# A change to a kernel

A Trainium2 kernel in raw Bass. Each change is traced through the code before it is run; then its result is given, and at the end why.

## The inputs

From the reference program:

~~~python
D_MODEL = 1024
BATCH = 1
SEQ = 1024
DEPTH = 1
CTX_LEN = 256
GRID_W = 64
D_MIX = D_MODEL
W_A = D_MIX // 4
W_B = D_MIX // 4
W_C = D_MIX // 4
W_D = D_MIX - W_A - W_B - W_C
MLSTM_HEADS = 4
MLSTM_HD = W_A // MLSTM_HEADS
MLSTM_CHUNK = 64
SGU_GROUPS = 4
SGU_GD = W_B // SGU_GROUPS
SGU_CHUNK = 128
CONV_WIDTH = 31
CONV_PAD = CONV_WIDTH // 2
S5_P = 16
S5_GROUPS = W_D // S5_P
S5_N = 64
D_FF = -(-8 * D_MODEL // (3 * 256)) * 256
ALPHA = (2 * DEPTH) ** 0.25
BETA = (8 * DEPTH) ** -0.25
LN_EPS = 1e-5
OFF_B = 4 * W_A + 4 * MLSTM_HEADS
OFF_C = OFF_B + 2 * W_B
OFF_D = OFF_C + 2 * W_C
P_IN = OFF_D + W_D
_first_inputs = first_inputs
_narrow_inputs = first_inputs
EPS = 1e-6
CONV_WIDTH_2 = 4
MIX_WIDTH = 2 * D_MODEL
ATT_HEAD_DIM = 64
ATT_WIDTH = MIX_WIDTH // 4
ATT_HEADS = ATT_WIDTH // ATT_HEAD_DIM
Q_BLOCK = 128
SSD_HEAD_DIM = 64
SSD_WIDTH = MIX_WIDTH // 2
SSD_HEADS = SSD_WIDTH // SSD_HEAD_DIM
SSD_GROUPS = 2
SSD_STATE = 128
SSD_CHUNK = 128
DT_MIN = 0.001
def setup_inputs(seed=0):
    out = dict(first_inputs(seed))
    for name, value in second_inputs(seed + 1).items():
        if name != "x":
            out[name + "_2"] = value
    return out
def setup_inputs(seed=0):
    import zlib
    import numpy as np
    out = dict(_drawn_inputs(seed))
    spreads = {}
    factors = {'s5_glu_b': 8.0,
     'norm_g_2': 6.458,
     'q_norm_g_2': 8.0,
     'k_norm_g_2': 8.0,
     'forget_b_2': 8.0,
     'ssd_conv_b_2': 64.0,
     'ssd_dt_bias_2': 2.919,
     'ssd_d_2': 200.0,
     'ssd_norm_g_2': 47.361,
     'lru_conv_b_2': 8.0,
     'lru_w_a_2': 6.585,
     'lru_b_a_2': 200.0,
     'lru_w_x_2': 3.319,
     'lru_b_x_2': 64.0}
    for name, (base, spread) in spreads.items():
        noise = np.random.default_rng([zlib.crc32(name.encode()), seed]).standard_normal(out[name].shape)
        drawn = base * np.exp(spread * noise) if base else spread * noise
        out[name] = jnp.asarray(drawn.astype(out[name].dtype))
    for name, factor in factors.items():
        out[name] = (out[name] * factor).astype(out[name].dtype)
    return out
~~~

## The kernel

This version passes the check below. Parts that the changes do not touch are left out, as marked.

~~~python
import math
from contextlib import ExitStack, contextmanager
import concourse.bass as bass
from concourse import mybir
P = 128
F32 = mybir.dt.float32
ALU = mybir.AluOpType
ACT = mybir.ActivationFunctionType
AX = mybir.AxisListType.X
PSB = 512
D = 1024
KT = D // P
T = 1024
NT = T // P
HALF = 512
TC = 256
# ... lines 17 to 49 left out
MIX_W = 2 * D
MT = MIX_W // P
# ... lines 52 to 61 left out
    def view(self, at, *shape, parts=P):
        n = math.prod(shape)
        assert at + n <= self.size, (at, shape)
        if at < X0:
            assert at + n <= X0
            v = self.t[0:parts, at:at + n]
        else:
            v = self.work[0:parts, at - X0:at - X0 + n]
        if len(shape) == 2:
            v = v.rearrange("p (a b) -> p a b", b=shape[1])
        elif len(shape) == 3:
            v = v.rearrange("p (a b c) -> p a b c", b=shape[1], c=shape[2])
        return v
# ... lines 75 to 97 left out
BASE = 2048
assert M_SMALL + 384 <= BASE
TILE8 = KT * T
H0 = BASE
X0 = H0 + TILE8
C0 = X0 + TILE8
Z0 = C0 + KT * TC
# ... lines 105 to 161 left out
def rounded(nc, S, name, at, *shape):
    return nc.alloc_sbuf_tensor_at(name, [P, *shape], FR, offset=S.base + 4 * at)
def psum(nc, ctx, name, *shape):
    return ctx.enter_context(nc.psum_tensor(name, [P, *shape], F32))
def col(S, name, i=0, n=1, parts=slice(0, P)):
# ... lines 167 to 170 left out
def stage_constants(nc, I, S):
    with memory(S) as ctx:
        s = semaphores(nc, S, ctx, "c", "memset masks rows x0 x1 cin turned x_out h_out cols silu dve")
        m = semaphores(nc, S, ctx, "ca", "w0 w1 w2 w3 w4 w5 w6 w7 done rowc rowd turned zero pick")
        A = S.arena
# ... lines 176 to 183 left out
        B = 4
        ps = psum(nc, ctx, "c_turn", B, PSB)
# ... lines 186 to 199 left out
        with block_of(nc, S) as block:
# ... lines 201 to 271 left out
            def _(pe):
# ... lines 273 to 301 left out
                for p, pack in enumerate(PACKS):
                    k = sum(n for _, n in pack)
                    pe.transpose(ps[:, p, 0:k], rows[0:k, p, :], S.ident[0:k, 0:k]).then_inc(s.turned, 1)
# ... lines 305 to 321 left out
            def _(dve):
# ... lines 323 to 336 left out
                for p, pack in enumerate(PACKS):
                    k = sum(n for _, n in pack)
                    dve.wait_ge(s.turned, N_TURNS + p + 1)
                    nc.vector.tensor_copy(S.cols[:, at:at + k], ps[:, p, 0:k]).then_inc(s.cols, 1)
# ... lines 341 to 374 left out
def stage_mlstm(nc, I, S):
    A = S.arena
# ... lines 377 to 383 left out
    W = A.view(z, 4, 4 * P)
# ... lines 385 to 395 left out
    part = (slice(0, 64), slice(64, 128))
    order = [NT, NT + 1] + list(range(NT))
# ... lines 398 to 403 left out
    with memory(S) as ctx:
        s = semaphores(nc, S, ctx, "ml", "kt ktc vs st stc rows dd m0 m1 scores w ahead states intra inter scaled sum dve"
# ... lines 406 to 409 left out
        with block_of(nc, S) as block:
            @block.tensor
            def _(pe):
# ... lines 413 to 422 left out
                def out(i):
# ... lines 424 to 434 left out
                    if i:
                        pe.wait_ge(s.sum, i)
# ... lines 437 to 555 left out
            def _(dve):
# ... lines 557 to 577 left out
                def combine(i):
# ... lines 579 to 581 left out
                    nc.vector.tensor_tensor(v, v, pI[:, :, 0:4 * V1], ALU.add).then_inc(s.sum, 1)
                def divide(r):
# ... lines 584 to 586 left out
                    dve.wait_ge(s.sum, 2 * r + 2)
# ... lines 588 to 659 left out
    A = S.arena
# ... lines 661 to 674 left out
    V.T = [A.view(SV0, S5G, P), A.view(X0 + V.N_CA, S5G, P)]
# ... lines 676 to 689 left out
def stage_front(nc, I, S):
    V = s5_views(S)
    A = S.arena
    DT, NS = 2 * KT, S5CC + S5C
    w = I["w_in"].rearrange("l (k p) n -> p (l k) n", p=P)
    tiles = [8, 9, 10, 11, 6, 7, 4, 5, 2, 3, 0, 1]
# ... lines 696 to 764 left out
    with memory(S) as ctx:
# ... lines 766 to 778 left out
        cut = [slice(0, HALF), slice(HALF, T)]
        gated_bank = lambda q: pt[:, :] if q == 2 else pa[:, q % 3, :]
        with block_of(nc, S) as block:
            @block.sync
            def _(sp):
# ... lines 784 to 787 left out
                sp.dma_start(ring[1], w[:, :, first[tiles[1]]:first[tiles[1]] + P]).then_inc(loaded[1], 16)
# ... lines 789 to 836 left out
            def _(pe):
# ... lines 838 to 927 left out
                def gate_sums():
                    pe.wait_ge(q.lf, 1)
                    for d in range(2):
                        heads = slice(4 * d, 4 * d + 4)
                        for some, own, before in ((range(NT), S.t_le if d == 0 else S.t_ge, d == 0),
                                                  (range(NT, N), S.t_gt if d == 0 else S.t_lt, d == 1)):
                            a, e = some[0], some[-1] + 1
                            mm = pe.matmul(b_sum[:, a:e, heads], own, lf[:, a:e, heads], start=True, stop=False,
                                           skip_group_check=True)
# ... lines 937 to 1015 left out
            def _(act):
                act.dma_start(ring[0], w[:, :, first[tiles[0]]:first[tiles[0]] + P]).then_inc(loaded[0], 16)
# ... lines 1018 to 1020 left out
                for n in range(2, 4):
                    act.dma_start(ring[n], w[:, :, first[tiles[n]]:first[tiles[n]] + P]).then_inc(loaded[n], 16)
# ... lines 1023 to 1095 left out
            def _(dve):
# ... lines 1097 to 1286 left out
                def gate_logs():
# ... lines 1288 to 1298 left out
                    nc.vector.tensor_tensor(lf, fg, gx, ALU.subtract).then_inc(q.lf, 1)
                    dve.wait_ge(q.sums, 1)
                    for d in range(2):
                        heads = slice(4 * d, 4 * d + 4)
                        nc.vector.tensor_tensor(S.a[:, 0:NT, heads], kinds[:, 0:NT, d, 0, :], b_sum[:, 0:NT, heads],
                                                ALU.subtract).then_inc(q.a, 1)
# ... lines 1305 to 1385 left out
def stage_s5(nc, I, S):
    V = s5_views(S)
    A = S.arena
# ... lines 1389 to 1411 left out
    with memory(S) as ctx:
        s = semaphores(nc, S, ctx, "s6", "back back2 gw dve v read out gelu turned2 ys table glu sig zeros m_hi m_lo")
# ... lines 1414 to 1418 left out
        with block_of(nc, S) as block:
            @block.sync
            def _(sp):
# ... lines 1422 to 1429 left out
                sp.dma_start(wv1, S.spill[:, V.N_CA:V.N_CA + 4 * T].rearrange("p (r n) -> p r n", r=2)[:, :, T:2 * T])\
                    .then_inc(s.back, 16)
# ... lines 1432 to 1443 left out
            def _(pe):
# ... lines 1445 to 1462 left out
                def inputs(n):
                    if n >= 4:
                        pe.wait_ge(s.read, n - 3)
                    if n == KT:
                        pe.wait_ge(s.back, 16)
# ... lines 1468 to 1556 left out
            def _(dve):
# ... lines 1558 to 1598 left out
                for d in range(2):
                    dve.wait_ge(s.m_hi, d + 1)
                    nc.vector.tensor_tensor(M_parts[0:8, 4 * d + 2:4 * d + 4, :], S.M[d].rearrange("p (a b) -> p a b", b=HALF),
                                            f32(M_parts[0:8, 4 * d:4 * d + 2, :]), ALU.subtract).then_inc(s.m_lo, 1)
# ... lines 1603 to 1631 left out
THREE = ((0, 0), (0, 1), (1, 0))
# ... lines 1633 to 1640 left out
def product_order():
    order = [(1, 0)]
# ... lines 1643 to 1662 left out
def stage_back(nc, I, S):
# ... lines 1664 to 1684 left out
    w_part = [rounded(nc, S, f"b{i}_part", w0 + 2816 * i, 2, KT * P) for i in range(2)]
# ... lines 1686 to 1704 left out
    cut = [slice(0, HALF), slice(HALF, T)]
# ... lines 1706 to 1737 left out
    with ExitStack() as ctx:
# ... lines 1739 to 1760 left out
        with nc.Block() as block:
            @block.sync
            def _(sp):
# ... lines 1764 to 1856 left out
                for j in range(4 * PAIRS):
# ... lines 1858 to 1864 left out
                    if j == PAIRS - 2:
                        for i in range(2):
                            sp.wait_ge(stored2[i], 16 * PAIRS)
                        sp.dma_start(r[:, 0:HK, cut[0]], kept_r[:, 0:HK, cut[0]]).then_inc(s.back, 16)
                    if j == PAIRS:
                        sp.wait_ge(s.hid_lo, FT)
                        sp.wait_ge(s.back, 16)
                        sp.dma_start(r[:, HK:, cut[0]], kept_r[:, HK:, cut[0]]).then_inc(s.back, 16)
# ... lines 1873 to 1876 left out
            def _(pool):
# ... lines 1878 to 1906 left out
                def sum_2(p):
# ... lines 1908 to 1910 left out
                    pool.tensor_tensor(sums_w[:, 1, :, :], sums_w[:, 0, :, :], a11(p), ALU.subtract).then_inc(s.sw, 1)
                def sum_3(p):
                    if p:
                        pool.wait_ge(s.lo, split(7, p - 1))
                    pool.tensor_tensor(sums_w[:, 2, :, :], a11(p), up(p, 0), ALU.subtract).then_inc(s.sw, 1)
                def sum_4(p):
# ... lines 1917 to 1919 left out
                    pool.tensor_tensor(sums_w[:, 3, :, :], a12(p), sums_w[:, 1, :, :], ALU.subtract).then_inc(s.sw, 1)
# ... lines 1921 to 1946 left out
            def _(pe):
# ... lines 1948 to 1960 left out
                def variance_in(g):
                    bank = pn[:, 0 if g == 5 else 1, :]
# ... lines 1963 to 1965 left out
                    pe.matmul(bank, S.ones, acc_b, start=False, stop=True).then_inc(s.var, 1)
                def variance_of(g, bank=1):
                    pe.wait_ge(s.acc, VAR_ACC[g] + 7)
                    pe.matmul(pn[:, bank, :], S.ones, acc, start=True, stop=True).then_inc(s.var, 1)
# ... lines 1970 to 1989 left out
                def product(n, middle=None):
# ... lines 1991 to 2014 left out
                    bank, moving = bank_of(kind, p), t_part[kind]
                    opens = kind in (1, 6, 5)
                    for k in range(HK):
# ... lines 2018 to 2020 left out
                        for j, (a, b) in enumerate(THREE):
                            mm = pe.matmul(bank, ring[n % 4][a][:, k, :], moving[:, b, k, :],
                                           start=(opens and k == 0 and j == 0), stop=(k == HK - 1 and j == 2),
                                           skip_group_check=not opens)
# ... lines 2025 to 2066 left out
                pe.wait_ge(s.last, 3)
# ... lines 2068 to 2078 left out
            def _(act):
                def y_hi(half, k):
                    nc.scalar.activation(y_part[half][:, 0, k, :], S.yT[:, k, cut[half]], ACT.Copy).then_inc(s.y_hi, 1)
                def hi(n):
# ... lines 2083 to 2085 left out
                    nc.scalar.activation(w_part[n % 2][:, 0, :], w_raw[:, n % 2, 0:KT * P], ACT.Copy).then_inc(s.hi, 1)
# ... lines 2087 to 2121 left out
                def hi_out(j):
# ... lines 2123 to 2134 left out
                    nc.scalar.activation(halves_of(w_part[j % 2][:, 0, :]), raw_out(j), ACT.Copy).then_inc(s.hi, 1)
# ... lines 2136 to 2196 left out
                def x(half, k):
                    if half == 0:
                        act.wait_ge(s.back, 16 * (k // HK + 1))
# ... lines 2200 to 2328 left out
            def _(dve):
                def y_lo(half, k):
                    dve.wait_ge(s.y_hi, KT * half + k + 1)
                    nc.vector.tensor_tensor(y_part[half][:, 1, k, :], S.yT[:, k, cut[half]],
                                            f32(y_part[half][:, 0, k, :]), ALU.subtract).then_inc(s.y_lo, 1)
                def lo(n, j):
                    dve.wait_ge(s.hi, n + 1)
                    nc.vector.tensor_tensor(w_part[j % 2][:, 1, :], w_raw[:, j % 2, 0:KT * P], f32(w_part[j % 2][:, 0, :]),
                                            ALU.subtract).then_inc(s.lo, 1)
                def lo_product(n):
                    kind, p = products[n]
                    dve.wait_ge(s.hi, FROM_A + n + 1)
                    nc.vector.tensor_tensor(ring[n % 4][1][:, :, :], raw_of(kind, p), f32(ring[n % 4][0][:, :, :]),
                                            ALU.subtract).then_inc(s.lo, 1)
                def lo_out(j):
                    dve.wait_ge(s.hi, FROM_B + j + 1)
                    nc.vector.tensor_tensor(halves_of(w_part[j % 2][:, 1, :]), raw_out(j),
                                            f32(halves_of(w_part[j % 2][:, 0, :])), ALU.subtract).then_inc(s.lo, 1)
# ... lines 2347 to 2359 left out
                def add_last(k):
                    dve.wait_ge(s.out, 3 * KT + k + 1)
                    if k > 1:
                        dve.wait_ge(s.last, k - 1)
                    else:
                        dve.wait_ge(s.sa1, 16 * 6)
                    nc.vector.tensor_tensor(acc_last, r[:, 0, cut[1]] if k == 1 else acc_last, r[:, k, cut[1]], ALU.add)\
                        .then_inc(s.last, 1)
# ... lines 2368 to 2388 left out
                def root(g, bank=1, eps=LN_EPS):
                    dve.wait_ge(s.var, VAR_MM[g + 1])
                    nc.vector.tensor_scalar(rs, pn[:, bank, :], 1.0 / D, eps, ALU.mult, ALU.add).then_inc(s.root, 1)
# ... lines 2392 to 2408 left out
                def h_lo(k):
                    kind, i = (1 if k < HK else 2), k % HK
                    dve.wait_ge(s.h_hi, k + 1)
                    nc.vector.tensor_tensor(t_part[kind][:, 1, i, :], t_raw[kind][:, i, :], f32(t_part[kind][:, 0, i, :]),
                                            ALU.subtract).then_inc(s.h_lo, 1)
# ... lines 2414 to 2430 left out
                def t_rest(kind, i):
                    dve.wait_ge(s.thi, T_ACT.index(kind) * HK + i + 1)
                    nc.vector.tensor_tensor(t_part[kind][:, 1, i, :], t_raw[kind][:, i, :], f32(t_part[kind][:, 0, i, :]),
                                            ALU.subtract).then_inc(s.tlo, 1)
# ... lines 2435 to 2463 left out
                def hid_lo(half, q):
                    for i in range(2):
                        k = 2 * q + i
                        dve.wait_ge(s.hid_hi, FT * half + k + 1)
                        nc.vector.tensor_tensor(hid_part[k][:, 1, :], staged(half, q)[:, i, :], f32(hid_part[k][:, 0, :]),
                                                ALU.subtract).then_inc(s.hid_lo, 1)
# ... lines 2470 to 2475 left out
                def rest(half, k):
                    dve.wait_ge(s.hh, KT * half + k + 1)
                    nc.vector.scalar_tensor_tensor(out=S.h2(1, k, half * HALF, HALF), in0=r[:, k, cut[half]],
                                                   scalar=col(S, "norm_g_2", k), in1=f32(S.h2(0, k, half * HALF, HALF)),
                                                   op0=ALU.mult, op1=ALU.subtract).then_inc(s.rest, 1)
# ... lines 2481 to 2621 left out
QK0 = Z0
# ... lines 2623 to 2627 left out
class Pieces:
# ... lines 2629 to 2631 left out
        self.part = rounded(nc, S, f"{name}_part", at + 2 * cap, slots, 2, cap)
# ... lines 2633 to 2635 left out
    def part_of(self, n, which, kt, cols):
        return self.part[:, n % self.slots, which, 0:kt * cols].rearrange("p (k c) -> p k c", c=cols)
# ... lines 2638 to 2643 left out
    A = S.arena
# ... lines 2645 to 2649 left out
class SsdProjection:
    QN, N_SC, N, CAP = 256, 12, 20, 1088
    def __init__(self, nc, I, S, ctx, ps, pt, raw, raw_taken, slot_taken, small_free, stored):
        self.nc, self.I, self.S, self.ps, self.pt, self.raw = nc, I, S, ps, pt, raw
        self.raw_taken, self.slot_taken, self.small_free, self.stored = raw_taken, slot_taken, small_free, stored
        A = S.arena
# ... lines 2656 to 2664 left out
        self.parts = [rounded(nc, S, f"sj_part{i}", at, 2, self.CAP) for i, at in enumerate(places)]
        S.ss_ident = rounded(nc, S, "ss_ident", YY0 + 2048, P)
        S.ss_early = rounded(nc, S, "ss_early", YY0 + 2048 + 128, P)
        self.R = A.view(XC0, SSD_H, P)
        self.quarters = [3, 0, 1, 2]
# ... lines 2670 to 2678 left out
    def part_of(self, n, which, kt, cols):
        return self.part(n)[:, which, 0:kt * cols].rearrange("p (k c) -> p k c", c=cols)
# ... lines 2681 to 2695 left out
    def lo(self, dve, n):
        s = self.s
        dve.wait_ge(s.hi, n + 1)
        self.nc.vector.tensor_tensor(self.part(n)[:, 1, 0:self.used(n)], self.raw[n % 2][:, 0:self.used(n)],
                                     self.part(n)[:, 0, 0:self.used(n)].bitcast(F32), ALU.subtract).then_inc(s.lo, 1)
# ... lines 2701 to 2723 left out
        s, S, u = self.s, self.S, self.unit(n, h)
# ... lines 2725 to 2727 left out
        part = [self.part_of(n, a, KT, P) for a in range(2)]
# ... lines 2729 to 2739 left out
    def tensor(self, pe, ready):
        s, S, ps, pt = self.s, self.S, self.ps, self.pt
# ... lines 2742 to 2832 left out
        s, S, V = self.s, self.S, self.V
# ... lines 2834 to 2841 left out
        nc, S, s, V = self.nc, self.S, self.s, self.V
# ... lines 2843 to 2881 left out
def stage_lru(nc, I, S):
    A = S.arena
    w = I["w_in_2"].rearrange("l (k p) n -> p (l k) n", p=P)
    xc, r, g, m2 = (A.view(Z0 + i * 4 * T, 4, T) for i in range(4))
    W = Pieces(nc, S, "lj", Z0 + 16 * T, 4, T)
# ... lines 2887 to 2894 left out
    S.att_part = rounded(nc, S, "aj_first", Z0, 2, 2, N_ATT)
    att_raw = [A.view(W.end + 3 * T + 64 + i * N_ATT, N_ATT) for i in range(2)]
    with memory(S) as ctx:
# ... lines 2898 to 2900 left out
        ps = psum(nc, ctx, "lj_ps", 4, PSB)
        pg = psum(nc, ctx, "lr_ps", 4, PSB)
        raw = (s.r0, s.r1)
        with block_of(nc, S) as block:
            @block.sync
            def _(sp):
                for n in range(8):
                    if n >= 2:
                        sp.wait_ge(s.lo, n - 1)
                    sp.dma_start(W.raw_of(n, KT, P), w[:, :, off[n]:off[n] + P]).then_inc(raw[n % 2], 16)
# ... lines 2911 to 2952 left out
            def _(act):
                def hi(n):
# ... lines 2955 to 2957 left out
                    W.hi(nc, n, T).then_inc(s.hi, 1)
# ... lines 2959 to 3006 left out
            def _(dve):
                step = Chain(dve, s.dve)
                nc.vector.memset(bd, 0.0).then_inc(s.zero, 1)
                def lo(n):
                    dve.wait_ge(s.hi, n + 1)
                    W.lo(nc, n, T).then_inc(s.lo, 1)
# ... lines 3013 to 3054 left out
                for m in range(4):
                    if m == 3:
                        for n in range(2):
                            dve.wait_ge(v.hi, n + 1)
                            nc.vector.tensor_tensor(S.att_part[:, n, 1, :], att_raw[n], S.att_part[:, n, 0, :].bitcast(F32),
                                                    ALU.subtract).then_inc(v.lo, 1)
                    dve.wait_ge(s.free, 10 + 2 * m)
                    nc.vector.tensor_tensor(m2[:, m, :], m2[:, m, :], z[m], ALU.mult).then_inc(s.mixed, 1)
def stage_project_att(nc, I, S):
    A = S.arena
    w = I["w_in_2"].rearrange("l (k p) n -> p (l k) n", p=P)
    VN = ATT_V
    FW = VN + ATT_H
    W = Pieces(nc, S, "aj", VB0 + 6 * T, 4, 4 * FW)
# ... lines 3069 to 3078 left out
    S.qk_r = [rounded(nc, S, f"at_qk{m}", FX0 + m * T, T) for m in range(8)]
    S.c_r = rounded(nc, S, "at_c", FX0 + 11 * T, T)
    S.late, S.early = A.view(C0 + T + 256, P), A.view(C0 + T + 384, P)
    S.pick_r = rounded(nc, S, "at_pick", C0 + T + 512, ATT_H)
# ... lines 3083 to 3089 left out
    def values_of(n, a):
        part = S.att_part[:, n, a, :] if n < 2 else W.part[:, n % 4, a, 0:used(n)]
        return part.rearrange("p (k c) -> p k c", c=width(n))
    with memory(S) as ctx:
        s = semaphores(nc, S, ctx, "aj", "r0 r1 hi lo done free bias act exped dve logs rows one squared mean eps root made")
        ps = psum(nc, ctx, "aj_ps", 4, PSB)
        pm = psum(nc, ctx, "aj_m", 2, PSB)
        pr = psum(nc, ctx, "aj_r", 2, PSB)
        raw = (s.r0, s.r1)
        with block_of(nc, S) as block:
            @block.sync
            def _(sp):
                for n in range(2, N):
                    if n >= 4:
                        sp.wait_ge(s.lo, n - 3)
                    if n < 4:
                        c, rows = halves[n // 2], slice(4 * (n % 2), 4 * (n % 2) + 4)
                        sp.dma_start(W.raw_of(n, 4, VN), w[:, rows, V_OFF + c * VN:V_OFF + (c + 1) * VN])\
                            .then_inc(raw[n % 2], 16)
                    else:
                        a = first[n - 4]
                        sp.dma_start(W.raw_of(n, KT, P), w[:, :, a:a + P]).then_inc(raw[n % 2], 16)
# ... lines 3112 to 3114 left out
            def _(pe):
# ... lines 3116 to 3122 left out
                for x in range(2):
# ... lines 3124 to 3126 left out
                    for i in range(NT):
# ... lines 3128 to 3130 left out
                        for k in range(KT):
                            for j, (b, a) in enumerate(THREE):
                                mm = pe.matmul(ps[:, u % 4, 0:width(n)], S.h2(b, k, i * P, P),
# ... lines 3134 to 3136 left out
                for n in range(4, N):
                    m = n - 4
                    pe.wait_ge(s.lo, n - 1)
                    part = [W.part_of(n, a, KT, P) for a in range(2)]
                    for h in range(2):
                        u = U0 + 2 * m + h
                        pe.wait_ge(s.free, u - 3)
                        for k in range(KT):
                            for j, (a, b) in enumerate(THREE):
                                mm = pe.matmul(ps[:, u % 4, :], part[a][:, k, :], S.h2(b, k, h * HALF, HALF),
                                               start=(k == 0 and j == 0), stop=(k == KT - 1 and j == 2))
                        mm.then_inc(s.done, 1)
                    if m == 1:
                        pe.wait_ge(s.logs, 1)
                        for i in range(NT):
                            t = pe.transpose(pr[0:ATT_H, i // 4, (i % 4) * P:(i % 4 + 1) * P], ww[:, i, :], S.ident)
# ... lines 3153 to 3156 left out
            def _(act):
                def hi(n):
# ... lines 3159 to 3161 left out
                    W.hi(nc, n, used(n)).then_inc(s.hi, 1)
# ... lines 3163 to 3167 left out
                for x in range(2):
                    for i in range(NT):
                        u = NT * x + i
                        act.wait_ge(s.done, u + 1)
                        if x == 0:
                            nc.scalar.activation(f[:, i, :], ps[:, u % 4, VN:FW], ACT.Copy)
                        c = halves[x]
                        nc.scalar.activation(v[:, i, 2 * c:2 * c + 2, 0:3:2, :],
                                             ps[:, u % 4, 0:VN].rearrange("p (a e d) -> p a e d", e=2, d=ATT_HD),
# ... lines 3177 to 3184 left out
                for m in range(12):
                    if m + 6 < N:
                        hi(m + 6)
                    for h in range(2):
                        u = U0 + 2 * m + h
                        act.wait_ge(s.done, u + 1)
                        if m < 8:
                            nc.scalar.activation(qk[:, m, h * HALF:(h + 1) * HALF], ps[:, u % 4, :], ACT.Copy)\
                                .then_inc(s.free, 1)
                        else:
                            nc.scalar.activation(za[:, m - 8, h * HALF:(h + 1) * HALF], ps[:, u % 4, :], ACT.Silu)\
# ... lines 3196 to 3204 left out
            def _(dve):
                step = Chain(dve, s.dve)
                def lo(n):
                    dve.wait_ge(s.hi, n - 1)
                    W.lo(nc, n, used(n)).then_inc(s.lo, 1)
# ... lines 3210 to 3222 left out
                nc.vector.tensor_tensor(ww, ww, f, ALU.subtract).then_inc(s.logs, 1)
# ... lines 3224 to 3234 left out
                for m in range(12):
                    if m + 6 < N:
                        lo(m + 6)
                    if m == 2:
                        dve.wait_ge(s.rows, 1)
                        nc.vector.tensor_tensor_scan(S.crow, one, pr[0:ATT_H, :, :].rearrange("p a b -> p (a b)"), 0.0,
# ... lines 3241 to 3251 left out
                for half in range(2):
# ... lines 3253 to 3255 left out
                    nc.vector.tensor_tensor(S.c_r[at + 32:at + 40, :], S.crow, S.c_r[0:8, :].bitcast(F32), ALU.subtract)
# ... lines 3257 to 3262 left out
def stage_attention(nc, I, S):
    A = S.arena
    NP, G = ATT_H // 2, 4
    qk = A.view(QK0, 8, T)
# ... lines 3267 to 3275 left out
    inv = A.view(ML0 + 2 * T, 2, HALF)
    MR = rounded(nc, S, "at_MR", ML0 + 3 * T, 2, HALF)
    at = C0 + T
    ones_r = rounded(nc, S, "at_ones", at, P)
    hi = rounded(nc, S, "at_hi", at + 528, 2, G, 2)
    hi32 = hi[:, :, :, :].bitcast(F32)
    ct = A.view(at + 560, NT, ATT_H)
    mx = A.view(at + 624, 2 * G * 2, 2).rearrange("p (x i e) n -> p x i e n", x=2, e=2)
    nm = A.view(at + 656, 2 * G, 2).rearrange("p (x i) e -> p x i e", x=2)
    r16 = A.view(at + 688, 2, 64)[0:16]
    part = (slice(0, 64), slice(64, 128))
# ... lines 3287 to 3292 stand in the diff
        p, g = halves[n]
        return [(p, i, c) for i in range(G * g, G * g + G) for c in range(g + 1)]
    def weights_of(n):
        p, g = halves[n]
        return [(p, g, j) for j in range(G * g + G)]
    order = [(0, "max", u) for u in scores_of(0)] + [(0, "turn", None)] + [(1, "max", u) for u in scores_of(1)]
    for n in range(H):
        ahead = scores_of(n + 2) if n + 2 < H else []
        for b, u in enumerate(weights_of(n)):
            order.append((n, "soft", u))
            if b == 1 and n + 1 < H:
                order.append((n + 1, "turn", None))
            if ahead:
                order.append((n + 2, "max", ahead[b]))
    max_units = [(n, *u) for n, kind, u in order if kind == "max"]
    soft_units = [u for n in range(H) for u in weights_of(n)]
    nth_max = {u: k for k, u in enumerate(max_units)}
    nth_end = {u: k for k, u in enumerate(u for u in max_units if (u[3] + 1) * HALF > u[2] * P)}
    nth_soft = {u: k for k, u in enumerate(soft_units)}
    last_soft = [nth_soft[weights_of(n)[-1]] for n in range(H)]
    def key_width(i, c):
        return min(HALF, (i + 1) * P - c * HALF)
    def ends(i, c):
        return (c + 1) * HALF > i * P
    def query_columns(g, j):
# ... lines 3318 to 3326 stand in the diff
        for n, kind, u in order:
            if kind == "max":
                k = nth_max[(n, *u)]
                for e in range(2):
                    banks[(n, u, e)] = len(freed)
                    freed.append((s.logits, 2 * k + e + 1))
            elif kind == "turn":
                banks[(n, "turn")] = len(freed)
                freed.append((s.mr, n + 1))
        with block_of(nc, S) as block:
            @block.sync
            def _(sp):
                sp.dma_start(A.view(H0, TILE8), S.kept_mix[0]).then_inc(s.back, 16)
                for n in range(H - 1):
# ... lines 3341 to 3344 left out
                    if n >= 2:
                        sp.wait_ge(s.away, 16 * n - 16)
                    sp.dma_start(r16[:, n % 2, :], S.sums[0][n].rearrange("e (q s) -> (e q) s", s=64))\
                        .then_inc(fro[n % 2], 16)
                    if n == H - 3:
                        sp.wait_ge(s.scores, 2 * len(max_units))
                        sp.dma_start(W.raw_of(0, MT, P), w_out[:, :, 0:P]).then_inc(s.fw0, 16)
                        sp.wait_ge(s.fw0, 16)
                        sp.dma_start(W.raw_of(1, MT, P), w_out[:, :, P:2 * P]).then_inc(s.fw1, 16)
                sp.wait_ge(s.back, 16)
                sp.wait_ge(s.fw1, 16)
            @block.tensor
            def _(pe):
# ... lines 3358 to 3377 left out
                for n, kind, u in order:
                    if kind == "max":
# ... lines 3380 to 3384 left out
                        for e in range(2):
                            free(banks[(n, u, e)])
                            pe.matmul(pr[:, x[e], 0:w], qk_r[p][part[e], i * P:(i + 1) * P],
                                      qk_r[4 + p][part[e], c * HALF:c * HALF + w], start=True, stop=False)
                        for e in range(2):
                            mm = pe.matmul(pr[:, x[e], 0:w], pick_r[rows[e], 2 * p + e:2 * p + e + 1].broadcast_to([40, P]),
                                           c_r[rows[e], c * HALF:c * HALF + w], start=False, stop=True)
                            mm.then_inc(s.scores, 1)
                    elif kind == "turn":
                        pe.wait_ge(s.x, n + 1)
                        free(banks[(n, "turn")])
                        for i in range(G):
                            t = pe.transpose(pr[:, banks[(n, "turn")] % 3, i * P:(i + 1) * P], X[:, G * (n % 2) + i, :], S.ident)
                        t.then_inc(s.turned, 1)
                    else:
# ... lines 3400 to 3402 left out
                        if j == 0:
                            pe.wait_ge(s.mr, n + 1)
# ... lines 3405 to 3407 left out
                                pe.wait_ge(s.exped, 2 * k + e - 2)
                            pe.matmul(pw[:, y[e], a:HALF], ones_r[part[e], :], MR[part[e], n % 2, a:HALF],
                                      start=True, stop=False)
                        for e in range(2):
                            mm = pe.matmul(pw[:, y[e], a:HALF], qk[part[e], 4 + p, j * P:(j + 1) * P],
                                           qk[part[e], p, g * HALF + a:(g + 1) * HALF], start=False, stop=True)
                            mm.then_inc(s.soft, 1)
# ... lines 3415 to 3420 stand in the diff
                nc.scalar.activation(ct, po[:, 0, 0:64].rearrange("p (i h) -> p i h", h=ATT_H), ACT.Copy)\
                    .then_inc(s.ctc, 1)
                act.wait_ge(s.ctc, 1)
                nc.scalar.activation(qk_r[5][:, :], qk[:, 5, :], ACT.Copy).then_inc(s.q_a, 1)
                def numerators(n):
                    act.wait_ge(s.pv, last_soft[n] + 1)
                    if n >= 2:
# ... lines 3428 to 3430 left out
                for n, kind, u in order:
                    if kind == "turn":
                        act.wait_ge(s.turned, n + 1)
                        if n >= 2:
                            act.wait_ge(s.soft, 2 * last_soft[n - 2] + 2)
                        nc.scalar.activation(MR[:, n % 2, :], pr[:, banks[(n, "turn")] % 3, :], ACT.Copy).then_inc(s.mr, 1)
                    elif kind == "soft":
# ... lines 3438 to 3442 left out
                        for e in range(2):
                            act.wait_ge(s.soft, 2 * k + e + 1)
# ... lines 3445 to 3454 left out
                        if n == H - 1 and j in (2, 3):
                            act.wait_ge(s.fw0, 16)
                            nc.scalar.activation(W.part[:, 0, 0, (j - 2) * T:(j - 1) * T],
                                                 W.raw[0][:, (j - 2) * T:(j - 1) * T], ACT.Copy).then_inc(s.fhi, 1)
                numerators(H - 1)
                for e in range(2):
                    nc.scalar.activation(inv[part[e], (H - 1) % 2, :], po[part[1 - e], e, :], ACT.Copy).then_inc(s.num, 1)
            @block.gpsimd
            def _(pool):
                pool.memset(ones_r[:, :].bitcast(F32), 1.0).then_inc(s.set, 1)
                for n, (p, g) in enumerate(halves[:H - 1]):
                    cut = slice(g * HALF, (g + 1) * HALF)
                    pool.wait_ge(s.num, 2 * n + 2)
                    pool.tensor_tensor(num[:, n % 2, :], num[:, n % 2, :], za[:, p, cut], ALU.mult).then_inc(s.zaed, 1)
                    pool.wait_ge(s.rec, n + 1)
                    pool.dma_start(S.sums[1][n].rearrange("e (q s) -> (e q) s", s=64), r16[:, n % 2, :])\
                        .then_inc(s.away, 16)
                    pool.wait_ge(s.away, 16 * n + 16)
                    if n >= 2:
                        pool.wait_ge(s.out, n - 1)
                    for e in range(2):
                        pool.dma_start(inv[part[e], n % 2, :], S.sums[1][n, e:e + 1, :].broadcast_to([64, HALF]))\
                            .then_inc(s.bcast, 16)
                    pool.wait_ge(s.bcast, 32 * n + 32)
                    pool.wait_ge(s.zaed, n + 1)
                    pool.tensor_tensor(mix[:, p, cut], num[:, n % 2, :], inv[:, n % 2, :], ALU.mult).then_inc(s.out, 1)
            @block.vector
            def _(dve):
# ... lines 3483 to 3485 left out
                def sums(n):
                    dve.wait_ge(s.pv, last_soft[n] + 1)
# ... lines 3488 to 3492 left out
                def reciprocals(n):
                    dve.wait_ge(fro[n % 2], 16 * (n // 2 + 1))
                    nc.vector.reciprocal(r16[:, n % 2, :], r16[:, n % 2, :]).then_inc(s.rec, 1)
                for n, kind, u in order:
                    if kind == "max":
# ... lines 3498 to 3500 left out
                        for e in range(2):
                            dve.wait_ge(s.scores, 2 * k + e + 1)
                            if ends(i, c):
                                b = pr[:, banks[(n, u, e)] % 3, w - P:w]
                                nc.vector.tensor_tensor(b, b, late, ALU.add).then_inc(s.late, 1)
                                dve.wait_ge(s.late, nth_end[(n, *u)] * 2 + e + 1)
                            nc.vector.tensor_reduce(mx[:, n % 2, i % G, e, c:c + 1], pr[:, banks[(n, u, e)] % 3, 0:w], AX,
                                                    ALU.max).then_inc(s.logits, 1)
                        if u == scores_of(n)[-1]:
# ... lines 3510 to 3517 left out
                            nc.vector.tensor_tensor(xs[:, :, :, 1], nm[:, n % 2, :, :], hi32[:, n % 2, :, :],
                                                    ALU.subtract).then_inc(s.x, 1)
                    elif kind == "soft":
                        p, g, j = u
                        if j >= G * g:
                            k = nth_soft[u]
                            a = query_columns(g, j)
                            for e in range(2):
                                dve.wait_ge(s.soft, 2 * k + e + 1)
                                b = pw[:, (2 * k + e) % 3, a:a + P]
                                nc.vector.tensor_tensor(b, b, early, ALU.add).then_inc(s.early, 1)
                        if j == 0 and n:
# ... lines 3530 to 3535 stand in the diff
                                nc.vector.tensor_tensor(W.part[:, 0, 1, a * T:(a + 1) * T], W.raw[0][:, a * T:(a + 1) * T],
                                                        W.part[:, 0, 0, a * T:(a + 1) * T].bitcast(F32), ALU.subtract)\
                                    .then_inc(s.flo, 1)
                reciprocals(H - 2)
                n, (p, g) = H - 1, halves[H - 1]
                dve.wait_ge(s.num, 2 * H)
                nc.vector.tensor_tensor(num[:, n % 2, :], num[:, n % 2, :], za[:, p, g * HALF:(g + 1) * HALF], ALU.mult)\
                    .then_inc(s.last, 1)
                dve.wait_ge(s.num, 2 * H + 2)
                nc.vector.reciprocal(inv[:, n % 2, :], inv[:, n % 2, :]).then_inc(s.inv, 1)
                dve.wait_ge(s.inv, 1)
                dve.wait_ge(s.last, 1)
                nc.vector.tensor_tensor(mix[:, p, g * HALF:(g + 1) * HALF], num[:, n % 2, :], inv[:, n % 2, :], ALU.mult)
def stage_ssd(nc, I, S):
    A = S.arena
# ... lines 3551 to 3573 left out
    with memory(S) as ctx:
        s = semaphores(nc, S, ctx, "ss", "consts sent R skip xdt xds G seg E M offs decayed added Y summed y_ok kept st_mm"
                                      " upd sq ms root inv diag turned outa outd")
        pa = psum(nc, ctx, "ss_a", 3, PSB)
        pg = psum(nc, ctx, "ss_g", PSB)
        pd = psum(nc, ctx, "ss_d", 2, PSB)
        po = psum(nc, ctx, "ss_o", 2, PSB)
        with block_of(nc, S) as block:
# ... lines 3582 to 3703 left out
            def _(dve):
# ... lines 3705 to 3712 left out
                def norm(c):
                    dve.wait_ge(s.root, c + 1)
                    nc.vector.reciprocal(ms[:, c, :], ms[:, c, :]).then_inc(s.inv, 1)
                    dve.wait_ge(s.inv, c + 1)
# ... lines 3717 to 3765 left out
                            k = nc.vector.tensor_copy(st, flat(po[:, :, :]))
                        k.then_inc(s.upd, 1)
                mean(NC - 1)
                norm(NC - 1)
                out(NC - 2)
                out(NC - 1)
# ... lines 3772 to 3779 stand in the diff
    ot = [A.view(Z0 + 16 * T + i * T, NT, P) for i in range(2)]
# ... lines 3781 to 3790 stand in the diff
        if k < 4 or k >= 12:
            return v[2 if k < 4 else 3][:, k % 4, h * HALF:(h + 1) * HALF]
        return v[h][:, :, (k - 4) * P:(k - 3) * P]
# ... lines 3794 to 3800 stand in the diff
            @block.sync
            def _(sp):
                def load(n):
                    if n > 2:
                        sp.wait_ge(s.lo, n - 2)
                    sp.dma_start(W.raw_of(n, MT, P), w[:, :, n * P:(n + 1) * P]).then_inc(raw[n % 2], 16)
                sp.dma_start(A.view(ML0, 4 * T), S.kept_mix[1]).then_inc(s.lru, 16)
                for n in range(KT):
                    if n >= 2:
                        load(n)
                        sp.wait_ge(s.sum, 2 * n - 2)
                    sp.dma_start(x2[n % 2], kept[:, n, :]).then_inc(xs[n % 2], 16)
# ... lines 3813 to 3821 left out
            def _(pe):
                def turn(n):
                    pe.wait_ge(s.sum, 2 * n + 2)
# ... lines 3825 to 3829 left out
                    t.then_inc(s.turned, 1)
                for n in range(KT):
                    if n:
                        pe.wait_ge(s.lo, n)
                    part = [W.part_of(n, a, MT, P) for a in range(2)]
                    for h in range(2):
# ... lines 3836 to 3847 stand in the diff
                turn(KT - 1)
            @block.scalar
            def _(act):
                def hi(n):
                    if n >= 2:
                        act.wait_ge(raw[n % 2], 16 * (n // 2))
                        act.wait_ge(s.done, 2 * n - 2)
                    W.hi(nc, n, 2 * T).then_inc(s.hi, 1)
# ... lines 3856 to 3863 left out
                for kind, v, i in parts:
                    if v == 3 and i == 0:
                        act.wait_ge(s.lru, 16)
                    nc.scalar.activation(part_at(HI[v], kind, i), part_at(A.view(H0 + 4 * v * T, 4, T), kind, i), ACT.Copy)\
                        .then_inc(s.mhi, 1)
# ... lines 3869 to 3875 left out
            def _(dve):
                def lo(n):
                    dve.wait_ge(s.hi, n)
                    W.lo(nc, n, 2 * T).then_inc(s.lo, 1)
                for n, (kind, v, i) in enumerate(parts):
                    dve.wait_ge(s.mhi, n + 1)
                    nc.vector.tensor_tensor(part_at(LO[v], kind, i), part_at(A.view(H0 + 4 * v * T, 4, T), kind, i),
                                            part_at(HI[v], kind, i).bitcast(F32), ALU.subtract).then_inc(s.mlo, 1)
                lo(1)
                for n in range(KT):
                    dve.wait_ge(xs[n % 2], 16 * (n // 2 + 1))
                    if n:
                        dve.wait_ge(s.turned, n)
                    for h in range(2):
# ... lines 3890 to 3896 stand in the diff
    A = S.arena
    S.xT = A.view(X0, KT, T)
    S.ctxT = A.view(C0, KT, TC)
    S.z = A.view(Z0, Z_TILES, T)
    S.kct = A.view(KC0, NTC, W_MIX)
    S.vt = A.view(VT0, (NT + NTC) * HEADS, HD + 1)
    S.gates = A.view(GT0, NT + NTC, 16)
    S.sv = A.view(SV0, NT, W_MIX)
    S.htok = A.view(Z0 + 10 * T, NT * HEADS, HD).rearrange("p (i h) d -> p i h d", h=HEADS)
    S.crow = A.view(C0, T)[0:ATT_H, :]
def build(nc, I, out, upto=99, dumps=()):
    used_semaphores[0] = 0
    with ExitStack() as ctx:
        S = Views()
        S.group = None
        S.base = -(-nc.sbuf_base // 32) * 32
        arena = ctx.enter_context(nc.sbuf_tensor("arena", [P, X0], F32))
        A = S.arena = Arena(arena, SIZE)
        S.ident, S.ones, S.mean, S.t_le, S.t_ge, S.t_lt, S.t_gt, S.blk = (
            A.view(m, P) for m in (M_IDENT, M_ONES, M_MEAN, M_TLE, M_TGE, M_TLT, M_TGT, M_BLK))
        S.cols = A.view(M_COLS, N_COLS)
        S.mod = A.view(M_MOD, 48, 2)
        S.cs = A.view(M_CS, KT, 2)
        S.sc1 = A.view(M_SC1, KT, 2)
        S.sc2 = A.view(M_SC2, KT)
        S.x_w, S.x_b, S.h_w, S.h_b = (A.view(M_WX + 8 * i, KT) for i in range(4))
        S.hT = A.view(H0, KT, T)
        S.yT = S.hT
        S.a = A.view(M_SMALL, NT + NTC, 8)
        S.expn = A.view(M_SMALL + 80, NT, 8)
        S.u = A.view(M_SMALL + 144, NT + NTC, 8)
        S.w_in = A.view(M_SMALL + 224, NT, 8).rearrange("p i (e a d) -> p i e a d", e=2, a=2)
        S.floor = A.view(M_SMALL + 288, NT, 8).rearrange("p i (e a d) -> p i e a d", e=2, a=2)
        S.decay = A.view(M_SMALL + 352, NT, 4)
        S.M = [A.view(H0 + d * T, T)[0:8, :] for d in range(2)]
        S.out = out
        S.kept = [nc.dram_tensor(f"kept_{i}", (P, TILE8), F32, kind="Internal").ap() for i in range(2)]
        S.kept_r = nc.dram_tensor("kept_r", (P, KT, T), F32, kind="Internal").ap()
        S.kept_hid = nc.dram_tensor("kept_hid", (P, 2, FT, HALF), F32, kind="Internal").ap()
        S.spill = nc.dram_tensor("spilled", (P, 10752), F32, kind="Internal").ap()
        S.kept_u = nc.dram_tensor("kept_u", (P, 2, S5L, S5C + 2 * S5CC), F32, kind="Internal").ap()
        S.sums = [nc.dram_tensor(f"sums_{i}", (2 * ATT_H, 2, HALF), F32, kind="Internal").ap() for i in range(2)]
        S.kept_mix = [nc.dram_tensor(f"kept_mix_{i}", (P, k * T), F32, kind="Internal").ap() for i, k in enumerate((8, 4))]
        S.first_half = rounded(nc, S, "h_part", X0, 2, KT, HALF)
        S.second_half = rounded(nc, S, "h2_part", H0, KT, T)
        S.h2 = lambda part, k, at, n: S.first_half[:, part, k, at:at + n] if at < HALF else \
            S.second_half[:, k, part * HALF + at - HALF:part * HALF + at - HALF + n]
        n = 0
        for number, phase in enumerate(PHASES):
            with ExitStack() as memory_of_phase:
# ... lines 3947 to 3952 left out
                for i, (d, at, k) in enumerate(dumps):
# ... lines 3954 to 3975 left out
~~~

## The check

Each version is built for the chip and then run in the instruction-level simulator with its race detector on. The run must end, and the outputs must be finite and agree with the reference within bounds. A version can fail by a data race, a semaphore race, a deadlock, NaN or inf, wrong values, a read of memory that it has not written, or a refusal by the build. The simulator fills memory that was never written with NaN and refuses most reads of bytes that still belong to an earlier tile. The race detector takes semaphore waits and drains, with what follows from them, as order. Queue order serves between TensorE's matmuls and transposes, except in the row-tile case below; on another engine it does not order a compute instruction's write after an earlier compute instruction's read, whatever the distance. It also counts as data races, when nothing orders them, two engines on one PSUM bank and 32-partition quadrant, reads included; two matmuls from different row tiles of one tiling mode into one bank and quadrant; and two Pool instructions in which different Q7 cores both read or both write the same 16 partitions, the cores being counted from each operand's start partition. A wait on an engine's compute instruction covers its earlier compute instructions. Most reads of SBUF or PSUM bytes last written under another tensor's name are refused, padding included.

## Change 1, to the kernel above

~~~diff
--- before.py
+++ after.py
@@ -3287,6 +3287,10 @@
     rows = (slice(0, 40), slice(64, 104))
     W = S.w_fo = Pieces(nc, S, "fo", FX0, 2, 2 * T)
     w_out = I["w_out_2"].rearrange("l (k p) n -> p (l k) n", p=P)
+    S.fo_early = rounded(nc, S, "fo_early", QK0, 8, T)
+    mix_hi = S.fo_early[:, 0:8:2, :]
+    mix_raw = A.view(H0, 4, T)
+    mix_lo = S.fo_early_lo = rounded(nc, S, "fo_early_lo", H0, 4, T)
     halves = [(p, g) for p in range(NP) for g in range(2)]
     H = len(halves)
     def scores_of(n):
@@ -3318,9 +3322,10 @@
         return max(0, (j - G * g) * P)
     with memory(S) as ctx:
         s = semaphores(nc, S, ctx, "at", "set ct ctc q_a scores late early logits m hi x turned mr soft exped pv num sums to"
-                                         " fro0 fro1 rec away bcast zaed inv out back fw0 fw1 fhi flo last")
+                                         " fro0 fro1 rec away bcast zaed inv out back fw0 fw1 fhi flo last mhi mlo")
         fro = (s.fro0, s.fro1)
-        pr = psum(nc, ctx, "at_s", 3, PSB)
+        S.to_the_end = ExitStack()
+        pr = S.fo_banks = psum(nc, S.to_the_end, "at_s", 3, PSB)
         pw = psum(nc, ctx, "at_w", 3, PSB)
         po = psum(nc, ctx, "at_o", 2, PSB)
         banks, freed = {}, []
@@ -3415,6 +3420,15 @@
                         if k:
                             values(k - 1)
                 values(len(soft_units) - 1)
+                pe.wait_ge(s.mr, H)
+                pe.wait_ge(s.flo, 2)
+                w_part = [W.part_of(0, a, MT, P) for a in range(2)]
+                for k in range(KT):
+                    if k % 2 == 0:
+                        pe.wait_ge(s.mlo, k // 2 + 1)
+                    for i, (a, b) in enumerate(THREE):
+                        pe.matmul(pr[:, 0, :], w_part[a][:, 4 + k, :], (mix_hi, mix_lo)[b][:, :, k * P:(k + 1) * P],
+                                  start=(k == 0 and i == 0), stop=False, skip_group_check=True)
             @block.scalar
             def _(act):
                 act.wait_ge(s.ct, 1)
@@ -3530,6 +3544,15 @@
                             sums(n - 1)
                         if j == 0 and n >= 2:
                             reciprocals(n - 2)
+                        if n == H - 1 and j < 4:
+                            quarter = slice(2 * P * j, 2 * P * (j + 1))
+                            if j == 0:
+                                dve.wait_ge(s.back, 16)
+                                dve.wait_ge(s.soft, 2 * last_soft[H - 3] + 2)
+                            nc.vector.tensor_copy(mix_hi[:, :, quarter], mix_raw[:, :, quarter]).then_inc(s.mhi, 1)
+                            dve.wait_ge(s.mhi, j + 1)
+                            nc.vector.tensor_tensor(mix_lo[:, :, quarter], mix_raw[:, :, quarter],
+                                                    mix_hi[:, :, quarter].bitcast(F32), ALU.subtract).then_inc(s.mlo, 1)
                         if n == H - 1 and j == 4:
                             for a in range(2):
                                 dve.wait_ge(s.fhi, a + 1)
@@ -3772,8 +3795,9 @@
 def stage_out(nc, I, S):
     A = S.arena
     w = I["w_out_2"].rearrange("l (k p) n -> p (l k) n", p=P)
-    HI = [rounded(nc, S, f"fo_hi{i}", Z0 + 4 * i * T, 4, T) for i in range(4)]
-    LO = [rounded(nc, S, f"fo_lo{i}", H0 + 4 * i * T, 4, T) for i in range(4)]
+    HI = [S.fo_early[:, i:8:2, :] for i in range(2)] + \
+        [rounded(nc, S, f"fo_hi{i}", Z0 + 4 * i * T, 4, T) for i in range(2, 4)]
+    LO = [S.fo_early_lo] + [rounded(nc, S, f"fo_lo{i}", H0 + 4 * i * T, 4, T) for i in range(1, 4)]
     W = S.w_fo
     x2 = [A.view(C0 + i * T, T) for i in range(2)]
     r = A.view(W.end, T)
@@ -3781,10 +3805,9 @@
     assert W.end + T <= SIZE and FX0 >= Z0 + 18 * T
     kept = S.kept[1].rearrange("p (k t) -> p k t", t=T)
     out = S.out.rearrange("b (i p) f -> p (b i) f", p=P)
-    parts = [("quarters", 0, i) for i in range(4)] + [("tiles", q // 4, q % 4) for q in range(8, 16)] + \
-        [("quarters", 1, i) for i in range(4)]
+    parts = [("tiles", q // 4, q % 4) for q in range(8, 16)] + [("quarters", 1, i) for i in range(4)]
     def ready(k, h):
-        return (k - 4) // 2 + 1 + 12 * h if 4 <= k < 12 else 5 + k if k < 4 else k - 3
+        return (k - 4) // 2 + 1 + 8 if 4 <= k < 12 else 1 + k if k < 4 else k - 7
     def part_at(v, kind, i):
         return v[:, :, i * 2 * P:(i + 1) * 2 * P] if kind == "quarters" else v[:, i, :]
     def moving(v, k, h):
@@ -3794,7 +3817,9 @@
     order = list(range(4, 12)) + list(range(4)) + list(range(12, 16))
     with memory(S) as ctx:
         s = semaphores(nc, S, ctx, "fo", "r0 r1 hi lo lru mhi mlo done x0 x1 sum turned copied o0 o1")
-        ps = psum(nc, ctx, "fo_ps", 4, PSB)
+        ctx.push(S.to_the_end)
+        fourth = psum(nc, ctx, "fo_ps", PSB)
+        bank = lambda u: S.fo_banks[:, u % 4, :] if u % 4 < 3 else fourth[:, :]
         pt = psum(nc, ctx, "fo_t", 4, PSB)
         raw, xs, sent = (s.r0, s.r1), (s.x0, s.x1), (s.o0, s.o1)
         with block_of(nc, S) as block:
@@ -3836,12 +3861,13 @@
                         u = 2 * n + h
                         if u >= 4:
                             pe.wait_ge(s.sum, u - 3)
-                        for k in order:
+                        for k in order if u else order[8:]:
                             if n == 0:
                                 pe.wait_ge(s.mlo, ready(k, h))
                             for j, (a, b) in enumerate(THREE):
-                                mm = pe.matmul(ps[:, u % 4, :], part[a][:, k, :], moving((HI, LO)[b], k, h),
-                                               start=(k == order[0] and j == 0), stop=(k == order[-1] and j == 2))
+                                mm = pe.matmul(bank(u), part[a][:, k, :], moving((HI, LO)[b], k, h),
+                                               start=(u > 0 and k == order[0] and j == 0),
+                                               stop=(k == order[-1] and j == 2), skip_group_check=(u == 0))
                         mm.then_inc(s.done, 1)
                         if n and h == 0:
                             turn(n - 1)
@@ -3890,7 +3916,7 @@
                         u = 2 * n + h
                         cut = slice(h * HALF, (h + 1) * HALF)
                         dve.wait_ge(s.done, u + 1)
-                        nc.vector.tensor_tensor(r[:, cut], ps[:, u % 4, :], x2[n % 2][:, cut], ALU.add).then_inc(s.sum, 1)
+                        nc.vector.tensor_tensor(r[:, cut], bank(u), x2[n % 2][:, cut], ALU.add).then_inc(s.sum, 1)
                     if n + 2 < KT:
                         lo(n + 2)
 def mixer_views(S):
~~~

### Trace

1. Hunks in order.
 - Attention, top: adds `fo_early` at QK0 (8 tiles), `mix_hi` = its tiles 0,2,4,6, `mix_raw` at H0 (4 tiles), and `fo_early_lo` over the same H0 bytes.
 - Semaphores `mhi mlo` are added. `pr` (3 banks) moves to the separate stack `S.to_the_end`.
 - PE tail: 24 matmuls into `pr[:, 0, :]`, the group left open.
 - DVE: at `n == H - 1`, j = 0..3, writes hi then lo quarters.
 - stage_out: HI[0]/HI[1] become the even/odd tiles of `fo_early`, and LO[0] becomes `fo_early_lo`.
 - `parts` loses 4 quarters and `ready` changes.
 - PSUM is three old banks plus `fourth`, with `bank(u)`.
 - u = 0 runs `order[8:]` without a start flag, and the DVE sum reads `bank(u)`.

2. Do the `mix_hi` tiles still have readers? ATT_HEADS is 2048/4/64 = 8, so NP = 4 and H = 8. `qk` is `A.view(QK0, 8, T)`, and a soft matmul of pair p reads tiles p and 4+p. Tiles 0,2,4,6 belong to p = 0 and p = 2. The last p = 2 half is halves[5] = (2,1), which is H-3. The line `dve.wait_ge(s.soft, 2 * last_soft[H - 3] + 2)` waits for both increments of its last unit. Halves 6 and 7 read tiles 3 and 7, which are odd and untouched. Score matmuls read `qk_r`, a different buffer at FX0. The printed ACT copy reads `qk[:, 5, :]`, again odd. The even-tile choice is what keeps the write off live data.

3. Are the names right? Tiles 3 and 7 were last written through the work view and are read through it. `mix_hi` is read only through `fo_early`, after DVE wrote it. In stage_out, HI[1] = `fo_early[:, 1:8:2, :]` is written by ACT through that same tensor before any read. H0 is loaded by `sp.dma_start(A.view(H0, TILE8), S.kept_mix[0]).then_inc(s.back, 16)`. DVE waits `s.back` 16, then reads under the arena name. `fo_early_lo` overwrites exactly those bytes, and later reads use that name.

4. DVE's in-place subtract: for quarter j the copy reads `mix_raw` and then `dve.wait_ge(s.mhi, j + 1)` orders the read-back. The subtract reads `mix_raw[:, :, quarter]` and writes identical addresses element for element. The removed `parts` entries used the same H0 overlay. Quarters are disjoint, 256 columns each, so quarter 1 still finds raw bytes. Both SBUF inputs start at partition 0, so the quadrants match.

5. Is the matmul shape and data right? `mix_hi[:, :, k*P:(k+1)*P]` is [128, 4, 128], that is 512 moving columns into one 512-column fp32 bank. In stage_out, `moving` for 4 ≤ k < 12, h = 0 gives `v[0][:, :, (k-4)*P:(k-3)*P]`. The new loop uses `w_part[a][:, 4 + k, :]` for k = 0..7, the same pairs. u = 0 then takes `order[8:]` = 0..3, 12..15. Together that is all 16 tiles, once each, times THREE.

6. Are the PE operands ready? Weights: ACT writes W.part hi at j = 2, 3 (`fhi`), and DVE writes lo at j == 4 (`flo` 2). `pe.wait_ge(s.flo, 2)` covers lo, and DVE's own `fhi` waits carry hi. Data: k = 0 and 1 need `mlo` 1, k = 6 needs `mlo` 4. Four increments exist, j = 0..3. The `mlo` increment follows DVE's wait on `mhi`, so hi is covered.

7. Is bank 0 of `pr` free? Max units of n = 7 run during soft n = 5. Their DVE reductions come before `s.x` for 7, and the turn waits `pe.wait_ge(s.x, n + 1)`. ACT copies the turn and increments `mr`. `pe.wait_ge(s.mr, H)` demands 8, the exact number of turns. Every reader of the three banks has therefore finished. The earlier score matmuls came from 64-row tiles, but their completion is carried through `scores`, `x` and `mr`, so the row-tile exception in queue order does not bite.

8. Could the group be lost across the block boundary? The Trainium skill's PSUM page says a `first_mm` matmul clears the bank's bits, and later matmuls without it add where bits are set. The first matmul (k = 0, i = 0) has start, and covers all 512 columns and all quadrants. Afterwards no instruction touches bank 0 until u = 0 with `start=(u > 0 and ...)` false, which adds. `turn` outputs belong to another tensor; its line is left out, but `pt` is allocated for it. Bank 0's next user is u = 4, behind `pe.wait_ge(s.sum, u - 3)` = 1, after DVE read u = 0.

9. PSUM space and lifetime: attention holds 3 + 3 + 2 = 8 banks. On exit `pw` and `po` go and `pr` stays. stage_out adds 1 + 4, again 8. `ctx.push(S.to_the_end)` precedes `fourth` and `pt`, so on exit those release first and `pr` last, a clean stack order. A stage between attention and out would find only 5 banks. PHASES is left out, but `S.w_fo` and the in-place attention tiles already pass straight from one to the other.

10. New counts in stage_out: `parts` has 12 entries, indices 0..7 tiles of v = 2, 3, and 8..11 quarters of v = 1. `ready`: k = 0 gives 1, k = 3 gives 4, k = 12 gives 5, k = 15 gives 8, k = 4 gives 9, k = 11 gives 3 + 1 + 8 = 12. Each matches index + 1. The missing `+ 12 * h` is harmless, since with n = 0 the tiles 4..11 are reached only at h = 1. For n ≥ 1, h = 0 reads `fo_early` even tiles and `fo_early_lo`, finished in the previous stage and not rewritten.

11. Deadlock? At n = 7, j = 0 DVE waits soft of half 5, already ahead in PE's order, and depends on no later DVE work. DVE at j = 4 waits `fhi` 1, 2, which ACT gives at j = 2, 3, needing only soft results of those units. PE's new waits come after `values(len(soft_units) - 1)`, so ACT's final numerators are not held up, and DVE's `flo` precedes its tail. No cycle forms.

12. Races at the tail: Pool's `mix` writes and DVE's last multiply go to the attention part, read in stage_out as v = 2; H0's first four tiles are v = 0. The location of `mix` is in a left-out line, but v = 2 sits at H0 + 8T. New semaphores each have one incrementer, DVE. Semaphore totals are left out, and two more names is a small growth.

13. Weighing: nothing found fails. The riskiest access is DVE's write of `mix_hi` over live `qk`, closed by the soft wait for H-3 with the even-tile choice. The next is the accumulation left open in bank 0, closed by `s.mr` at H and the absence of another user. The residual doubt is the group check and the unprinted phase plumbing. The forecast is a pass.

Verdict before the run: it passes the check (chance of passing: 79 in 100).

### Result

The version passed the check. It also gave the right result on a Trainium2 chip.

## Why change 1 passed

A near version read memory that it had not written, or went out of bounds:

~~~text
RuntimeError: Attempt to read data for sbuf tensor fo_lo0_18122 (id: 110) accessed memory that's potentially conflicting with
  - fo_early_lo_16149 (line 163, 
~~~

From that version to this one:

~~~diff
--- before.py
+++ after.py
@@ -3291,5 +3291,5 @@
     mix_hi = S.fo_early[:, 0:8:2, :]
     mix_raw = A.view(H0, 4, T)
-    mix_lo = rounded(nc, S, "fo_early_lo", H0, 4, T)
+    mix_lo = S.fo_early_lo = rounded(nc, S, "fo_early_lo", H0, 4, T)
     halves = [(p, g) for p in range(NP) for g in range(2)]
     H = len(halves)
@@ -3798,5 +3798,5 @@
     HI = [S.fo_early[:, i:8:2, :] for i in range(2)] + \
         [rounded(nc, S, f"fo_hi{i}", Z0 + 4 * i * T, 4, T) for i in range(2, 4)]
-    LO = [rounded(nc, S, f"fo_lo{i}", H0 + 4 * i * T, 4, T) for i in range(4)]
+    LO = [S.fo_early_lo] + [rounded(nc, S, f"fo_lo{i}", H0 + 4 * i * T, 4, T) for i in range(1, 4)]
     W = S.w_fo
     x2 = [A.view(C0 + i * T, T) for i in range(2)]
~~~

The change computes part of the first output product while attention is still running, so bytes written in one stage are read in the next. The easiest break is the low half of the first four H0 tiles. DVE writes it through `mix_lo`, and `stage_out` reads it as `LO[0]`. The passing version stores that handle, `mix_lo = S.fo_early_lo = rounded(...)`, and reuses it in `LO = [S.fo_early_lo] + ...`.

The near version built a new `fo_lo0` over the same bytes. Since `parts` no longer holds the first four quarters, nothing wrote those bytes under that name. The message names the pair: a read of `fo_lo0` met `fo_early_lo`. The deciding rule is the check's: most reads of bytes last written under another tensor's name are refused, this matmul's among them. Both handles start at `H0` with shape 4, T, so the bytes would coincide; no run of the near version on a chip is shown.

Other risks are closed too. `dve.wait_ge(s.soft, 2 * last_soft[H - 3] + 2)` frees the even `qk` tiles. `pe.wait_ge(s.mr, H)` frees bank 0. `S.to_the_end` keeps the bank, and `start=(u > 0 and ...)` lets u = 0 add to the sum, as the Trainium skill's PSUM page describes for a matmul without `first_mm`.

The trace in hindsight. Step 3 decided it: it checks that `fo_early_lo` bytes are later read under that name. Step 11 has one false clause, "needing only soft results of those units": ACT also runs `act.wait_ge(s.fw0, 16)`. That load waits `s.scores` at `2 * len(max_units)`, and the score matmuls of half 7 run during the soft units of half 5, so that wait closes no cycle. The other counts hold on recount: 24 matmuls, 8 turns, 12 parts, 8 banks in each stage. Step 9 on PHASES and step 12 on where `mix` lies rested on left-out lines. The pass settles the open doubts on the group check, the banks kept across stages and the semaphore total.

To carry over. When a change moves the write of a buffer into an earlier stage and removes the later write, check that every later read goes through the same tensor handle, not a new tensor allocated over the same bytes.
